# A change to a kernel

A Trainium2 kernel in Tile. Each change is traced through the code before it is run; then its result is given, and at the end why.

## The inputs

From the reference program:

~~~python
D_MODEL = 1024
BATCH = 1
SEQ = 512
DEPTH = 2
N_MIXERS = 4
DN_ALPHA = (2.0 * DEPTH) ** 0.25
DN_BETA = (8.0 * DEPTH) ** -0.25
LN_EPS = 1e-5
GDN_HEADS = 8
GDN_DK = D_MODEL // GDN_HEADS
GDN_DV = D_MODEL // GDN_HEADS
GDN_CONV = 4
GDN_CHUNK = 64
RET_HEADS = 4
RET_DK = D_MODEL // RET_HEADS
RET_DV = 2 * D_MODEL // RET_HEADS
RET_CHUNK = 128
RET_ROPE_BASE = 10000.0
GMLP_CHUNK = 128
GMLP_WIDTH = 2 * D_MODEL
GMLP_GROUPS = 8
SB_HEADS = 16
SB_DH = D_MODEL // SB_HEADS
SB_BLOCK = 128
FFN_HIDDEN = ((8 * D_MODEL // 3 + 255) // 256) * 256
FFN_CONV = 3
F32 = jnp.float32
DEPTH_2 = 1
HG_HEADS = 4
HG_HD = 128
HG_WIDTH = HG_HEADS * HG_HD
HG_CHUNK = 64
NSA_HEADS = 8
NSA_KV_HEADS = 2
NSA_HD = 64
NSA_GROUP = NSA_HEADS // NSA_KV_HEADS
NSA_WIDTH = NSA_HEADS * NSA_HD
NSA_KV_WIDTH = NSA_KV_HEADS * NSA_HD
N_BRANCH = 3
CMP_BLOCK = 32
CMP_STRIDE = 16
CMP_HIDDEN = 256
SLC_BLOCK = 64
SLC_TOPK = 16
SLC_Q_CHUNK = 64
WIN = 512
WIN_Q_BLOCK = 128
ROPE_DIM = NSA_HD // 4
def setup_inputs(seed=0):
    out = dict(first_inputs(seed))
    for name, value in second_inputs(seed + 1).items():
        if name != "x":
            out[name + "_2"] = value
    return out
def setup_inputs(seed=0):
    import zlib
    import numpy as np
    out = dict(_drawn_inputs(seed))
    spreads = {}
    factors = {'cond_b': 8.0,
     'ada_b': 4.429,
     'ffn_conv_b': 8.0,
     'gdn_norm_w': 8.0,
     'norm1_g_2': 6.833,
     'hg_norm_g_2': 22.073,
     'q_norm_g_2': 93.804,
     'k_norm_g_2': 30.593,
     'pe_cmp_2': 200.0,
     'norm2_g_2': 20.198,
     'conv_b_2': 20.775}
    for name, (base, spread) in spreads.items():
        noise = np.random.default_rng([zlib.crc32(name.encode()), seed]).standard_normal(out[name].shape)
        drawn = base * np.exp(spread * noise) if base else spread * noise
        out[name] = __import__('jax').numpy.asarray(drawn.astype(out[name].dtype))
    for name, factor in factors.items():
        out[name] = (out[name] * factor).astype(out[name].dtype)
    return out
~~~

## The kernel

This version passes the check below. Parts that the changes do not touch are left out, as marked.

~~~python
import math
from contextlib import ExitStack
from functools import partial
from itertools import chain, product
import numpy as np
import concourse.bass as bass
import concourse.tile as tile
from concourse import mybir
from concourse._compat import with_exitstack
import concourse._compat as _compat
def _warn_once_fixed(msg, *args, **kwargs):
    kwargs.pop("level", None)
# ... lines 13 to 23 left out
OP = mybir.AluOpType
AX = mybir.AxisListType
PSUM = bass.MemoryType.PSUM
P = 128
T = 512
D = 1024
# ... lines 30 to 105 left out
def kernel_body(ctx: ExitStack, tc: tile.TileContext, a, out: bass.AP):
    nc = tc.nc
    SP = nc.sync
    strict = [False]
# ... lines 110 to 125 left out
    V, A, G, PE = [Engine(e) for e in (nc.vector, nc.scalar, nc.gpsimd, nc.tensor)]
# ... lines 127 to 129 left out
    cpool = ctx.enter_context(tc.tile_pool(name="cpool", bufs=1))
    wpool = ctx.enter_context(tc.tile_pool(name="wpool", bufs=1))
    apool = ctx.enter_context(tc.tile_pool(name="apool", bufs=1))
    tpool = ctx.enter_context(tc.tile_pool(name="tpool", bufs=1))
    psum = ctx.enter_context(tc.tile_pool(name="psum", bufs=1, space=PSUM))
    table = [None, None, [], None, None, None, None, None]
    SETS = {AF.Exp: "natural_log_exp_and_others", AF.Ln: "natural_log_exp_and_others", AF.Silu: "silu_and_others",
            AF.Sin: "silu_and_others"}
    def act(o, i, func, **kw):
        name = SETS.get(func)
        if name is None:
            return A.activation(o, i, func, **kw)
        use_set(name)
        r = A.activation(o, i, func, **kw)
        nosync(r, table[1])
        table[2].append(r)
        return r
# ... lines 147 to 152 left out
    UK = 2
    NA, NZ, NB, NT, NQ, NS = 48, 8, 3, 6, 10, 12
    def at(dt=F32, name="at"):
        return apool.tile([P, T], dt, name=name, tag="a", bufs=NA)
# ... lines 157 to 160 left out
    def tt(name="tt"):
        return tpool.tile([P, T], F32, name=name, tag="t", bufs=NT)
    def qt(name="qt", dt=F32):
        return tpool.tile([P, P], dt, name=name, tag="q", bufs=NQ)
    def sm(name="sm", n=64):
        return tpool.tile([P, 64], F32, name=name, tag="s", bufs=NS)[:, :n]
# ... lines 167 to 178 left out
        t_ = cpool.tile([P, n], F32, name="c_" + name)
# ... lines 180 to 196 left out
    ones = cpool.tile([P, P], F32, name="ones")
# ... lines 198 to 204 left out
        t_ = cpool.tile([P, 1], F32, name=name)
# ... lines 206 to 209 left out
    for half, src in ((0, vec), (1, vecb)):
# ... lines 211 to 219 left out
        raw = wpool.tile([P, UK, 256], F32, name="wr", tag="wr", bufs=4)[:, :nk]
# ... lines 221 to 247 left out
        PE.matmul(ps, w[0], h[0], start=first, stop=False)
        PE.matmul(ps, w[0], h[1], start=False, stop=False)
# ... lines 250 to 257 left out
        for _ in dense_gen(*args, **kw):
            pass
    later = []
    ALL, HALF = slice(0, T), [slice(0, T // 2), slice(T // 2, T)]
    def dense_gen(hs, src, groups, evac, feed=None, split_last=False, late_low=False, mid=None):
# ... lines 263 to 265 left out
        def products(k, cells, ts=ALL, own=False):
# ... lines 267 to 328 left out
    def dense_tm(hs, src, cols, evac, feed=None):
        kt = len(hs) if feed is None else 8
        ps = [psp("mmt") if feed and i in (1, 2) else mmp("mmt") for i in range(4)]
        for k0 in range(0, kt, UK):
# ... lines 333 to 353 left out
    def split(src, pool=None, names=("hh", "hl")):
# ... lines 355 to 357 left out
        table[5] = V.tensor_sub(lo, src, hi)
        return hi, lo
    def affine_split(src, ca, cb, eng=None):
        hi, lo = at(F32R, "hh"), at(F32R, "hl")
        f = tt("hf")
        if eng is A:
            act(f, src, AF.Identity, bias=cb, scale=ca)
        else:
            V.tensor_scalar(f, src, ca, cb, op0=OP.mult, op1=OP.add)
        act(hi, src, AF.Identity, bias=cb, scale=ca)
        table[3] = V.tensor_sub(lo, f, hi)
        return hi, lo
    first = []
    def feed_split(hs, k0, src, ca, cb, half=None, inner=()):
        if k0:
            for j in (k0, k0 + 1):
                hs.append(affine_split(src(j), ca(j), cb(j), A if j % 2 >= 2 else None))
            return
        if half == 0:
            first[:] = [[at(F32R, "hh") for _ in range(2)], [at(F32R, "hl") for _ in range(2)]]
            hs += list(zip(*first))
        ts = HALF[half]
        his, los = [[x[:, ts] for x in f] for f in first]
        f = tt("hf")
        fs = [f[:, t_] for t_ in HALF]
        x0 = src(0, ts)
        table[4] = V.tensor_scalar(his[0], x0, ca(0), cb(0), op0=OP.mult, op1=OP.add)
        for f in inner[:1]:
            f()
        V.tensor_scalar(fs[0], x0, ca(0), cb(0), op0=OP.mult, op1=OP.add)
        V.tensor_sub(los[0], fs[0], his[0])
        x1 = src(1, ts)
        table[7] = act(his[1], x1, AF.Identity, bias=cb(1), scale=ca(1))
        for f in inner[1:]:
            f()
        V.tensor_scalar(fs[1], x1, ca(1), cb(1), op0=OP.mult, op1=OP.add)
        table[3] = V.tensor_sub(los[1], fs[1], his[1])
    def rsqrt_newton(dst, y0, v, eps, tmp):
        V.scalar_tensor_tensor(tmp, y0, -0.5, y0, op0=OP.mult, op1=OP.mult)
        V.scalar_tensor_tensor(tmp, v, eps, tmp, op0=OP.add, op1=OP.mult)
        V.scalar_tensor_tensor(dst, tmp, 1.5, y0, op0=OP.add, op1=OP.mult)
    X = cpool.tile([P, 8, T], F32, name="X")
# ... lines 400 to 403 left out
    def rows_to_cols(ps, nblk, dst, bias, nq=4):
        sb = tt("rowsb")
        act(sb[:, :nblk * P], ps[:, :nblk * P], AF.Copy)
# ... lines 407 to 409 left out
        V.tensor_tensor(dst.rearrange("p (q b) -> p b q", b=nblk),
                        pt[:, :nblk * P].rearrange("p (b r) -> p b r", b=nblk)[:, :, 0:P:P // nq],
                        bias.rearrange("p (q b) -> p b q", b=nblk), op=OP.add)
    pc = psp("pc")
    for k in range(8):
        if k < 3:
            cw = bt(name="cw")
        elif k < 5:
# ... lines 418 to 421 left out
        else:
            cw = [zt(name="cw") for _ in range(2)]
            for hf in range(2):
                SP.dma_start(cw[hf], a["cond_w"][k * P:(k + 1) * P, hf * T:(hf + 1) * T])
        ck = col("c", k).to_broadcast([P, 32])
# ... lines 427 to 433 left out
    def first_loads(b):
        for k in range(8):
            aws[b, k] = at(name="aw")
            SP.dma_start(aws[b, k].rearrange("p (u n) -> p u n", u=2),
                         a["ada_w"][0, k * P:(k + 1) * P, :2 * D].rearrange("p (u n) -> p u n", u=2)[
# ... lines 439 to 448 left out
    def first_x(b):
        for k in (2 * b, 2 * b + 1):
# ... lines 451 to 455 left out
            act(X[:, k], px, AF.Copy)
        if b:
            acc = aws[b, 0]
            nosync(V.tensor_scalar(acc, acc, ecol[:, 0:1], None, op0=OP.mult), table[3])
            for k in range(1, 8):
                V.scalar_tensor_tensor(acc, aws[b, k], ecol[:, k:k + 1], acc, op0=OP.mult, op1=OP.add)
    def first_sum(b):
        pa = psp("pa")
        for k in range(1 if b else 8):
            for u in range(2):
                PE.matmul(pa[64 * u:64 * u + 64, :256],
                          ones[:, :64] if b else ecol[:, k:k + 1].to_broadcast([P, 64]),
# ... lines 468 to 470 left out
        act(aws[b][:, :256], pa[:, :256], AF.Copy)
    def first_rows(b, hs):
# ... lines 473 to 480 left out
        for k in (2 * b, 2 * b + 1):
            hs.append(affine_split(X[:, k], sc1[:, k:k + 1], mod[0][:, k:k + 1]))
    sc1 = sm("sc1", 8)
    jobs, late, done, cnt, pace = [], [], [], [0], [1, None]
    def paced(ins):
        if pace[1] is not None:
# ... lines 487 to 489 left out
    def ada_jobs(w, e, m, bname, vecs):
        for v in vecs:
            for n in (2 * v, 2 * v + 1):
                acc = []
                for k0 in range(0, 8, 2):
                    jobs.append((w, e, m, bname, n, k0, acc))
    def ada_step():
        if jobs:
# ... lines 498 to 500 left out
            late.append((jobs.pop(0), aw))
        if len(late) > 1 or (late and not jobs):
            (w, e, m, bname, n, k0, acc), aw = late.pop(0)
            if k0 == 0:
                acc.append(wpool.tile([P, T], F32, name="adacc", tag="adacc", bufs=2))
# ... lines 506 to 509 left out
            if k0 == 6:
                done.append(acc[0])
                if n % 2:
                    v, ps = n // 2, psp("pad")
                    for j in range(8):
                        PE.matmul(ps[:, j:j + 1], done[j // 4][:, j % 4 * P:j % 4 * P + P], ones[:, :1], start=True,
                                  stop=True)
                    V.tensor_tensor(m[:, v * 8:(v + 1) * 8], ps[:, :8], col(bname, v * 8, 8), op=OP.add)
                    done.clear()
    def tick():
        if quiet[0]:
            return
        cnt[0] += 1
        if cnt[0] % pace[0] == 0:
            ada_step()
    def ada_finish():
        while jobs or late:
            ada_step()
    def out_x():
        for i in range(4):
            for hf in range(2):
                po = psp("po")
                for k in range(4):
                    PE.transpose(po[:, k * P:(k + 1) * P], X[:, hf * 4 + k, i * P:(i + 1) * P], ident)
                ob = tt("ob")
                if hf:
                    V.tensor_copy(ob, po)
                else:
                    act(ob, po, AF.Copy)
                SP.dma_start(out[0, i * P:(i + 1) * P, hf * T:(hf + 1) * T], ob)
    def plus1(dst, src):
        V.tensor_scalar(dst, src, 1.0, None, op0=OP.add)
    def residual_norm(hs, src, gcol, more=None):
        s1, s2, m0 = tt("s1"), tt("s2"), tt("m0")
        st = {}
        def square(j, ts=ALL):
            if ts.start == 0:
                st[j] = s2 if j == 0 else tt("sq")
            act(st[j][:, ts], X[:, j, ts], AF.Square)
            return st[j]
        def shift():
            pm = psp("pm")
            PE.matmul(pm, ones, s1, start=True, stop=True)
            act(m0, pm, AF.Copy, scale=1.0 / 512)
            for i in range(4, 8):
                G.tensor_tensor(X[:, i], X[:, i], m0, op=OP.subtract)
        def squares(i):
            if i == 0:
                V.scalar_tensor_tensor(s1, m0, -4.0, s1, op0=OP.mult, op1=OP.add)
# ... lines 559 to 565 stand in the diff
            for ts in HALF:
                p = st["p", ts.start] = psp("pst").rearrange("p (a t) -> p a t", a=2)
                PE.matmul(p[:, 0], ones, s1[:, ts], start=True, stop=False)
                PE.matmul(p[:, 1], ones, s2[:, ts], start=False, stop=False)
        def evac(j, ps, ts=ALL):
            if ts.start and j == 6:
# ... lines 572 to 577 stand in the diff
            elif j in (2, 3, 4, 5):
                G.tensor_tensor(s1, s1, X[:, j], op=OP.add)
            if j == 3:
                later.append([1, shift])
                for i in range(4):
                    later.append([2 + i, partial(squares, i)])
            if j < 4:
                return
            sq = square(j, ts)
            if j in (4, 5):
                V.tensor_add(s2, s2, sq)
            if j == 5:
                later.append([2, sums])
            if j > 5:
# ... lines 592 to 601 stand in the diff
        def central(half):
            ts = HALF[half]
            if not half:
                for t_, n in ((dl, "dl"), (var, "var"), (y0, "y0")):
                    t_.append(tt(n))
                d2.append(st[7])
                z.append(st[6])
            p = st["p", ts.start]
            act(d2[0][:, ts], p[:, 0], AF.Square, scale=1.0 / D)
            act(dl[0][:, ts], p[:, 0], AF.Copy, scale=1.0 / D)
        def start(half):
            ts = HALF[half]
            p = st["p", ts.start]
            V.scalar_tensor_tensor(var[0][:, ts], p[:, 1], 1.0 / D, d2[0][:, ts], op0=OP.mult, op1=OP.subtract)
            act(y0[0][:, ts], var[0][:, ts], AF.Ln, bias=eps_l)
            if half:
                sub(G, 0, ts)
                sub(G, 1, ts)
        def sub(eng, j, ts):
            eng.tensor_tensor(X[:, j, ts], X[:, j, ts], dl[0][:, ts], op=OP.subtract)
        def estimate(half):
            ts = HALF[half]
            y, t_ = y0[0][:, ts], d2[0][:, ts]
            r = act(y, y, AF.Exp, scale=-0.5)
# ... lines 626 to 638 stand in the diff
            if not more:
                V.scalar_tensor_tensor(X[:, 0, ts], t_, 1.5, z[0][:, ts], op0=OP.add, op1=OP.mult)
        def final(half):
            ts = HALF[half]
            y, t_ = y0[0][:, ts], d2[0][:, ts]
            V.scalar_tensor_tensor(y, t_, 1.5, y, op0=OP.add, op1=OP.mult)
            if not half:
                sub(G, 3, ts)
                return
            for j in (2, 3):
                sub(G, j, ts)
            for j in range(4, 8):
                sub(G, j, ALL)
        dense_fm(hs, src, [[(g * 256, g)] for g in range(4)], evac, split_last=True)
        return (central, start, estimate, improve, final), y0[0], dl[0]
    def gain_cols(l, s):
        g1 = sm("g1", 8)
        V.tensor_scalar(g1, mod[l][:, s * 8:s * 8 + 8], 1.0 / ALPHA, 1.0 / ALPHA, op0=OP.mult, op1=OP.add)
        return g1
    def after_norm(norm, l, which, ml, sc, sh):
        (sums, start, estimate, improve, final), y0, _ = norm
        o = (2 * l + which) * 8
        g, b = col("ln_g", o, 8), col("ln_b", o, 8)
        ca, cb = sm("ca", 8), sm("cb", 8)
        V.scalar_tensor_tensor(ca, mod[ml][:, sc * 8:sc * 8 + 8], 1.0, g, op0=OP.add, op1=OP.mult)
        V.scalar_tensor_tensor(cb, mod[ml][:, sc * 8:sc * 8 + 8], 1.0, b, op0=OP.add, op1=OP.mult)
        V.tensor_add(cb, cb, mod[ml][:, sh * 8:sh * 8 + 8])
        def affine():
            for j in range(8):
                r = G.tensor_scalar(X[:, j], X[:, j], g[:, j:j + 1], b[:, j:j + 1], op0=OP.mult, op1=OP.add)
                nosync(r, table[3])
        def scaled(j, ts=ALL):
            if j == 0:
                improve(ts.start > 0)
                return X[:, j, ts]
            if j == 1:
                final(ts.start > 0)
            r = V.tensor_mul(X[:, j, ts], X[:, j, ts], y0[:, ts])
            if j > 1:
                nosync(r, table[4])
            return X[:, j, ts]
        hs = []
        def feed(k0, half=None):
            if k0 == 0:
                strict[0] = 2
                if half:
                    estimate(1)
            feed_split(hs, k0, scaled, lambda j: ca[:, j:j + 1], lambda j: cb[:, j:j + 1], half,
                       () if half else (partial(sums, 1), partial(start, 1)))
            strict[0] = False
# ... lines 689 to 691 left out
    def conv(ps, dst, taps, bias=None):
        K = len(taps)
        if bias is None:
            act(dst, ps, AF.Identity, scale=taps[K - 1])
        else:
            act(dst, ps, AF.Identity, scale=taps[K - 1], bias=bias)
# ... lines 698 to 700 left out
    def ffn(l, hs, feed, more=None, aside=None):
        gate = {}
        hid, hidb = {}, {}
        def ev(tag, ps):
# ... lines 705 to 711 left out
            def u1():
# ... lines 713 to 718 left out
                hid[j] = split(gate[j], (at, lambda *_: hl), ("uh", "ul"))
# ... lines 720 to 726 left out
        g2 = gain_cols(l, 5)
        return residual_norm([hid[j] for j in range(22)], a["ffn_down"][l], g2, more)
    def gdn(hs, feed, mid):
# ... lines 730 to 739 left out
        def ev(tag, ps):
# ... lines 741 to 744 left out
            st = {}
            def s0():
                st["a"] = tt("gacc")
                conv(ps, st["a"], taps((8, 0, 16)[kind] + h))
            def s1():
                acc = d = st["a"]
# ... lines 751 to 754 left out
                st["pt"] = transposed(d)
            def s2():
                pt = st["pt"]
# ... lines 758 to 767 left out
        dense_fm(hs, w, [[(1024, 0), (1280, 1), (1536, 2)], [(1792, 3)]], ev, feed, mid=mid)
        pab = mmp("pab")
        for k0 in range(0, 8, 4):
            abw = wpool.tile([P, UK, 256], F32, name="wr", tag="wr", bufs=4).rearrange(
                "p a b -> p (a b)").rearrange("p (k n) -> p k n", k=4)
# ... lines 773 to 782 left out
        act(par[:16, 2:3], par[:16, 1:2], AF.Exp)
        V.tensor_scalar(par[:16, 2:3], par[:16, 2:3], -1.0, None, op0=OP.mult)
        u, e1, sp = tt("abu"), tt("abe"), tt("abs")
        act(u[:16], pab[:16], AF.Identity, bias=par[:16, 0:1], scale=misc[:16, 0:1])
        V.scalar_tensor_tensor(e1[:16], u[:16], -1.0, u[:16], op0=OP.mult, op1=OP.min)
        act(e1[:16], e1[:16], AF.Exp)
        act(e1[:16], e1[:16], AF.Ln, bias=1.0)
# ... lines 790 to 804 left out
        act(beta, lb, AF.Exp)
        act(egc, gc, AF.Exp)
# ... lines 807 to 809 left out
        act(eglast, glast, AF.Exp)
        rr = cpool.tile([P, 64], F32, name="rr")
        rk, rq = rr[:, :32], rr[:, 32:]
        def l2norm(o):
            ln = sm("lnr", 32)
            act(ln, ssq[:, o:o + 32], AF.Ln, bias=eps_r)
            V.tensor_scalar(ln, ln, -0.5, None, op0=OP.mult)
            y0, tm = sm("y0", 32), sm("tm", 32)
            act(y0, ln, AF.Exp)
            rsqrt_newton(rr[:, o:o + 32], y0, ssq[:, o:o + 32], eps_r, tm)
# ... lines 820 to 823 left out
        act(brg, row1, AF.Exp)
        V.tensor_scalar(brg, brg, -1.0, None, op0=OP.mult)
        V.tensor_sub(kdec, glast, gc)
        act(kdec, kdec, AF.Exp)
        V.tensor_mul(kdec, kdec, rk)
        rc = qt("rc")
        for i, v in enumerate((row1, gc)):
# ... lines 831 to 840 left out
        def decayed(h, lhs, rhs, roff, dst):
# ... lines 842 to 848 left out
            for c in range(4):
                cs = slice(c * P, c * P + P)
                PE.matmul(pk[:, cs], lhs[:, cs], rhs[:, cs], start=True, stop=True)
            for c in range(4):
                j = h * 4 + c
                cs = slice(c * P, c * P + P)
# ... lines 855 to 891 left out
        def four(f, lhs, rhs):
            pq = psp("pq")
            for c in range(4):
                cs = slice(c * P, c * P + P)
# ... lines 896 to 927 left out
        S = [Sg[:, h * P:(h + 1) * P] for h in range(8)]
# ... lines 929 to 932 left out
        def gated_norm(c):
            cs = slice(c * P, c * P + P)
            ro, tm = sm("ro", 8), sm("rtm", 8)
# ... lines 936 to 955 left out
            def gated(h):
                def f():
# ... lines 958 to 960 left out
                    if c == 3:
                        res.append(split(zT[h]))
# ... lines 963 to 966 left out
        def step(c, h):
            cs, j, h0 = slice(c * P, c * P + P), h * 4 + c, h // 4 * 4
            d = {}
            def s0():
                if h == h0 and c < 3:
                    pk = psp("pkt")
                    for u in range(h0, h0 + 4):
                        PE.transpose(pk[:, (u - h0) * P:(u - h0 + 1) * P], kT[u][:, cs], ident)
                    kts[c, h0] = tt("kt")
                    act(kts[c, h0], pk, AF.Copy)
# ... lines 977 to 982 left out
                p1, p2 = mmp("sc1"), psp("sc2")
                d["p"] = [p1[:, :P], p1[:, P:2 * P], p1[:, 2 * P:3 * P], p2[:, :P], p2[:, P:2 * P]]
                if c == 0:
                    d["rp"] = vt[h][:, cs]
                else:
                    ro_ = kts["r", h0]
                    PE.matmul(d["p"][0], kT[h][:, cs], S[h], start=True, stop=True)
                    PE.matmul(d["p"][3], qT[h][:, cs], S[h], start=True, stop=True)
                    d["rp"], d["oi"] = ro_[:, 0, h - h0], ro_[:, 1, h - h0]
                    V.scalar_tensor_tensor(d["rp"], d["p"][0], brg[:, j:j + 1], vt[h][:, cs], op0=OP.mult, op1=OP.add)
                    act(d["oi"], d["p"][3], AF.Copy, scale=egc[:, j:j + 1])
            def s1():
                PE.matmul(d["p"][1], VT[h][:, cs], d["rp"], start=True, stop=True)
# ... lines 996 to 999 left out
                act(d["vn"], d["p"][1], AF.Copy)
            def s2():
                if c < 3:
                    PE.matmul(d["p"][2], kts[c, h0][:, (h - h0) * P:(h - h0 + 1) * P], d["vs"], start=True, stop=True)
                    if c == 0:
                        V.tensor_copy(S[h], d["p"][2])
                    else:
                        V.scalar_tensor_tensor(S[h], S[h], eglast[:, j:j + 1], d["p"][2], op0=OP.mult, op1=OP.add)
                PE.matmul(d["p"][4], Aq[h][:, cs], d["vn"], start=True, stop=True)
                if c == 0:
                    act(O[c, h], d["p"][4], AF.Copy)
# ... lines 1011 to 1016 left out
        strict[0] = True
        norms = []
        for t in range(len(steps) + 2):
# ... lines 1020 to 1026 left out
            if t >= 9 and (t - 9) % 8 == 0:
                norms.append(gated_norm((t - 9) // 8))
# ... lines 1029 to 1032 left out
        strict[0] = False
        return res
    def retention(hs, feed):
# ... lines 1036 to 1039 left out
        gam = [bt(name="gam") for _ in range(2)]
# ... lines 1041 to 1043 left out
        R, held = {}, {}
        def ev_qk(j, ps):
# ... lines 1046 to 1048 left out
            p1, p2 = held.pop(j - 1), held.pop(j)
            d1, d2 = at(name="rq1"), at(name="rq2")
            m2, m4 = tt("m2"), tt("m4")
            V.tensor_mul(d1, p1, rot[:, 0])
            V.tensor_mul(m2, p2, rot[:, 1])
            G.tensor_tensor(d1, d1, m2, op=OP.subtract)
            V.tensor_mul(d2, p1, rot[:, 1])
            V.tensor_mul(m4, p2, rot[:, 0])
            G.tensor_tensor(d2, d2, m4, op=OP.add)
# ... lines 1058 to 1063 left out
        for h in range(4):
            tiles = [at(name="AT") for _ in range(2)]
# ... lines 1066 to 1076 left out
        def ev_v(cc):
            def f(i, ps):
                h, hf = cc // 2, cc % 2
                if hf == 0:
                    vv[i, h] = at(name="rv")
                act(vv[i, h][:, hf * 256:hf * 256 + 256], ps, AF.Copy)
# ... lines 1083 to 1092 left out
        for h in range(4):
            o = []
            st, mv, rsd, tm = sm("bst", 24), sm("bmv", 8), sm("brs", 4), sm("btm", 4)
            for i in range(4):
# ... lines 1097 to 1099 left out
                V.bn_stats(st[:, 6 * i:6 * i + 6], po)
                V.bn_aggr(mv[:, 2 * i:2 * i + 2], st[:, 6 * i:6 * i + 6])
                oi = tt("ro")
                act(oi, po, AF.Copy)
                o.append(oi)
            act(rsd, mv[:, 1:8:2], AF.Ln, bias=eps_r)
            act(rsd, rsd, AF.Exp, scale=-0.5)
            rsqrt_newton(rsd, rsd, mv[:, 1:8:2], eps_r, tm)
            for i in range(4):
                V.tensor_scalar(o[i], o[i], mv[:, 2 * i:2 * i + 1], rsd[:, i:i + 1], op0=OP.subtract, op1=OP.mult)
            for d in range(4):
# ... lines 1111 to 1114 left out
                V.tensor_mul(g, g, pt)
                res.append(split(g))
        return res
    def rms_split(gname, sc, sh, pr):
        ca = sm("ca", 8)
        V.scalar_tensor_tensor(ca, mod[2][:, sc * 8:sc * 8 + 8], 1.0, col(gname, 0, 8), op0=OP.add, op1=OP.mult)
        var, y0, tm = tt("var"), tt("y0"), tt("tm")
        hs = []
        def row(j, ts=ALL):
            t_ = tt("xr")
            r = V.tensor_mul(t_[:, ts], X[:, j, ts], y0[:, ts])
            if j > 1:
                nosync(r, table[4])
            return t_[:, ts]
        def feed(k0, half=None):
            if k0 == 0:
                ts = HALF[half]
                act(var[:, ts], pr[half], AF.Copy, scale=1.0 / D)
                act(y0[:, ts], pr[half], AF.Ln, bias=eps_r, scale=1.0 / D)
                table[6] = act(y0[:, ts], y0[:, ts], AF.Exp, scale=-0.5)
                rsqrt_newton(y0[:, ts], y0[:, ts], var[:, ts], eps_r, tm[:, ts])
            feed_split(hs, k0, row, lambda j: ca[:, j:j + 1], lambda j: mod[2][:, sh * 8 + j:sh * 8 + j + 1], half)
        return hs, feed
    def norm_norm():
        g, b = col("ln_g", 24, 8), col("ln_b", 24, 8)
        cs_ = qt("nncols")[:, :64].rearrange("p (a b) -> p a b", a=8)
        g2, gb, b2, ca, gca, bca = [cs_[:, i] for i in range(6)]
        tot, sc_ = cs_[:, 6], cs_[:, 7]
        V.tensor_mul(g2, g, g)
        V.tensor_mul(gb, g, b)
        V.tensor_mul(b2, b, b)
        for i, x in enumerate((g2, gb, b2)):
            V.tensor_reduce(tot[:, i:i + 1], x, axis=AX.X, op=OP.add)
        pc_ = psp("pnn")
        PE.matmul(pc_[:, :3], ones, tot[:, :3], start=True, stop=True)
        V.tensor_scalar(sc_[:, 0:1], pc_[:, 0:1], -1.0 / D, None, op0=OP.mult)
        V.tensor_scalar(sc_[:, 1:2], pc_[:, 1:2], -2.0 / D, None, op0=OP.mult)
        V.tensor_scalar(sc_[:, 3:4], pc_[:, 2:3], 1.0 / D, 1e-6, op0=OP.mult, op1=OP.add)
        V.tensor_scalar(b2, g2, 2.0, sc_[:, 0:1], op0=OP.mult, op1=OP.add)
        V.tensor_scalar(gb, gb, 2.0, sc_[:, 1:2], op0=OP.mult, op1=OP.add)
        S = [at(name="nn%d" % i) for i in range(3)]
        p = []
        def more(j, sq, ts=ALL):
            if j == 4:
                ada_finish()
# ... lines 1160 to 1166 stand in the diff
                    V.scalar_tensor_tensor(S[i][:, ts], x[:, ts], w[:, j:j + 1], S[i][:, ts], op0=OP.mult, op1=OP.add)
            if j == 7:
# ... lines 1169 to 1190 stand in the diff
                V.tensor_mul(f, X[:, j, ts], yy[:, ts])
                V.scalar_tensor_tensor(f, f, gca[:, j:j + 1], c, op0=OP.mult, op1=OP.add)
# ... lines 1193 to 1217 stand in the diff
        def evac(j, ps, ts=ALL):
            V.scalar_tensor_tensor(X[:, j, ts], ps[:, ts], mod[2][:, gi * 8 + j:gi * 8 + j + 1], X[:, j, ts],
                                   op0=OP.mult, op1=OP.add)
            if squares is None:
                return
            if ts.start == 0:
                sqs[j] = s2 if j == 0 else tt("sq")
            sq = sqs[j]
            act(sq[:, ts], X[:, j, ts], AF.Square)
            if 0 < j < 6:
                V.tensor_add(s2, s2, sq)
            if j == 5:
                def sums():
                    for t_ in HALF:
                        squares.append(psp("prms")[:, t_])
                        PE.matmul(squares[-1], ones, s2[:, t_], start=True, stop=False)
                later.append([1, sums])
            if j > 5:
                PE.matmul(squares[ts.start > 0], ones, sq[:, ts], start=False, stop=j == 7)
        return dense_gen(hs, src, [[(g * 256, g)] for g in range(4)], evac, split_last=squares is not None)
    def residual2(*args):
        for _ in residual_gen(*args):
            pass
    def ffn2(hs, feed):
        gate, hid, hidb = {}, {}, {}
        def taps(j):
            return [col("conv_w_2", t_ * 44 + j) for t_ in range(3)], col("conv_b_2", j)
        def ev(tag, ps):
            j = tag % 64
            acc = tt("facc")
            def g1():
                gate[j] = acc
                act(acc, acc, AF.Silu)
            def u2():
                if 8 <= j < 14:
                    if j % 2 == 0:
                        hidb[0] = bt(F32R, "ulb")
                    hl = hidb[0][:, j % 2]
                else:
                    hl = (zt if j >= 14 else at)(F32R, "ul")
                hid[j] = split(gate[j], (at, lambda *_: hl), ("uh", "ul"))
            if tag < 64:
                return [lambda: conv(ps, acc, *taps(j)), g1]
            return [lambda: conv(ps, acc, *taps(22 + j)),
                    lambda: G.tensor_tensor(gate[j], gate[j], acc, op=OP.mult), u2]
# ... lines 1263 to 1267 left out
    def rope_tables():
# ... lines 1269 to 1274 left out
        V.tensor_tensor(ang, posf.unsqueeze(2).to_broadcast([P, 4, 8]), inv.unsqueeze(1).to_broadcast([P, 4, 8]),
# ... lines 1276 to 1278 left out
        V.tensor_scalar(rn, rn, magic, None, op0=OP.subtract)
# ... lines 1280 to 1285 left out
        V.tensor_scalar(rn, rc, math.pi, None, op0=OP.is_gt)
# ... lines 1287 to 1294 left out
        paced(SP.dma_start(gq, a["q_norm_g_2"].to_broadcast([P, 64])))
        paced(SP.dma_start(gk, a["k_norm_g_2"].rearrange("o b d -> o (b d)").to_broadcast([P, 192])))
        V.tensor_scalar(gq, gq, 0.125, None, op0=OP.mult)
        return rs, rc, gq, gk
    def gate_bounds():
# ... lines 1300 to 1302 left out
        paced(V.tensor_tensor(ltm, l0, l1, op=OP.max))
        V.tensor_sub(lb, l0, ltm)
        V.tensor_sub(olb, l1, ltm)
        act(lb, lb, AF.Exp)
        act(olb, olb, AF.Exp)
# ... lines 1308 to 1311 left out
        act(lnolb, olb, AF.Ln)
        return lb, olb, lnolb
    def mixer2(hs, feed):
# ... lines 1315 to 1319 left out
        def ev_h(tag, ps):
            kind, h = tag // 8, tag % 8
            if kind == 0:
                z, e = tt("hz"), tt("he")
                hk[h], hb[h] = at(name="hk"), at(name="hb")
                def s0():
                    act(z, ps, AF.Copy)
                    V.scalar_tensor_tensor(e, z, -1.0, z, op0=OP.mult, op1=OP.min)
                    act(e, e, AF.Exp)
                def s1():
                    act(e, e, AF.Ln, bias=1.0)
                    V.scalar_tensor_tensor(e, z, 0.0, e, op0=OP.min, op1=OP.subtract)
                    V.tensor_sub(hk[h], e, z)
                def s2():
                    act(hk[h], hk[h], AF.Exp, bias=lnolb[:, h:h + 1])
                    act(e, e, AF.Exp)
                def s3():
                    act(e, e, AF.Ln, bias=lb[:, h:h + 1], scale=olb[:, h:h + 1])
                    V.tensor_tensor_scan(hb[h], keep, e, 0.0, op0=OP.mult, op1=OP.add)
                return [s0, s1, s2, s3]
            elif kind == 1:
# ... lines 1341 to 1349 left out
        def ev_kv(br):
            def f(i, ps):
# ... lines 1352 to 1355 left out
                act(K[i][:, br * P:(br + 1) * P], ps[:, :P], AF.Copy)
                if br == 0:
                    act(K[i][:, 384:], ps[:, P:], AF.Copy)
                else:
                    act(VV[i][:, br - 1, :, 0:64], ps[:, P:].rearrange("p (g d) -> p g d", g=2), AF.Copy)
                if br == 2:
                    sq = tt("nsq")
                    G.tensor_tensor(sq[:, :384], K[i][:, :384], K[i][:, :384], op=OP.mult)
                    V.tensor_reduce(ssk[:, i * 6:i * 6 + 6], sq[:, :384].rearrange("p (n d) -> p n d", d=64),
                                    axis=AX.X, op=OP.add)
            return f
        def ev_q(hf):
            def f(i, ps):
                if hf == 0:
                    Q[i] = at(name="nQ")
                act(Q[i][:, hf * 256:(hf + 1) * 256], ps, AF.Copy)
                if hf == 1:
                    sq = tt("nsq")
                    G.tensor_tensor(sq, Q[i], Q[i], op=OP.mult)
                    V.tensor_reduce(ssq_[:, i * 8:i * 8 + 8], sq.rearrange("p (n d) -> p n d", d=64),
                                    axis=AX.X, op=OP.add)
            return f
        def nsa_norm(ss, r_):
            n = ss.shape[1]
            V.tensor_scalar(ss, ss, 1.0 / 64, None, op0=OP.mult)
            act(r_, ss, AF.Ln, bias=eps_r)
            act(r_, r_, AF.Exp, scale=-0.5)
            rsqrt_newton(r_, r_, ss, eps_r, sm("ntm", n))
        def rope(x3, n, i):
            cb = rc[:, i, :].unsqueeze(1).to_broadcast([P, n, 8])
            sb = rs[:, i, :].unsqueeze(1).to_broadcast([P, n, 8])
# ... lines 1387 to 1396 left out
        for hf in range(2):
            dense_tm(hs, w, [2048 + hf * 256], [ev_q(hf)])
        pg = mmp("png")
        for k0 in range(0, 8, 4):
            gw = wpool.tile([P, UK, 256], F32, name="wr", tag="wr", bufs=4).rearrange(
                "p a b -> p (a b)").rearrange("p (k n) -> p k n", k=4)
# ... lines 1403 to 1409 left out
        act(gz[:32], pg[:32], AF.Copy)
        dense_fm(hs, w, [[(512, 0), (768, 1)]], ev_h)
        V.scalar_tensor_tensor(ge[:32], gz[:32], -1.0, gz[:32], op0=OP.mult, op1=OP.min)
        act(ge[:32], ge[:32], AF.Exp)
        act(ge[:32], ge[:32], AF.Ln, bias=1.0)
        V.scalar_tensor_tensor(ge[:32], gz[:32], 0.0, ge[:32], op0=OP.min, op1=OP.subtract)
        act(ge[:32], ge[:32], AF.Exp)
# ... lines 1417 to 1498 left out
        for hf in range(2):
# ... lines 1500 to 1503 left out
        def compress():
            nonlocal kc
            for kv in range(2):
                for g in range(2):
                    y = yts[kv][:, g * 256:(g + 1) * 256]
                    for half in range(2):
                        o = xk[kv][half][:, :, g * 32:g * 32 + 31]
                        yy = y[:, half * 8:half * 8 + 248].rearrange("p (n l) -> p l n", l=8)
# ... lines 1512 to 1516 left out
            for k0 in range(0, 16, 2):
                raw = []
                for kv in range(2):
                    raw.append(wpool.tile([P, UK, 256], F32, name="wr", tag="wr", bufs=4))
# ... lines 1521 to 1535 left out
            for kv in range(2):
                w2.append(wpool.tile([P, UK, 256], F32, name="wr", tag="wr", bufs=4)[:, :, :128].rearrange(
# ... lines 1538 to 1558 left out
        def hgrn_head(h):
# ... lines 1560 to 1564 left out
            def job(l):
# ... lines 1566 to 1568 left out
                def s0():
                    x = d[l] = tt("hx")
                    b2 = b.rearrange("p (n w) -> p n w", w=2 * m)
# ... lines 1572 to 1582 left out
                def s3():
                    pl = d["p", l] = mmp("hpl")
                    for c in range(4):
                        cs = slice(c * P, c * P + P)
# ... lines 1587 to 1592 left out
            def state():
# ... lines 1594 to 1606 left out
                def s3():
                    pt = mmp("hpt")
                    for c in range(3):
                        cs = slice(c * P, c * P + P)
                        PE.transpose(pt[:, cs], d["ke"][:, cs], ident)
                    act(d["ke"][:, :384], pt[:, :384], AF.Copy)
                def s4():
                    pS = mmp("hpS")
                    for c in range(3):
                        cs = slice(c * P, c * P + P)
                        PE.matmul(pS[:, cs], d["ke"][:, cs], hv[c][:, h * P:(h + 1) * P], start=True, stop=True)
                    S = d["S"] = at(name="hS")
                    V.tensor_copy(S[:, :P], pS[:, :P])
                    for c in (1, 2):
                        cs = slice(c * P, c * P + P)
# ... lines 1622 to 1624 left out
            def out():
                ss, r_, tm = sm("hss", 4), sm("hr", 4), sm("htm", 4)
                def o0():
                    d["po"] = mmp("hpo")
                    for c in range(4):
                        cs = slice(c * P, c * P + P)
# ... lines 1631 to 1636 left out
                def o1():
                    for c in range(4):
                        cs = slice(c * P, c * P + P)
# ... lines 1640 to 1647 left out
                def o5():
                    for c in range(4):
                        cs = slice(c * P, c * P + P)
# ... lines 1651 to 1686 left out
        st = {}
# ... lines 1688 to 1824 left out
        strict[0] = STRICT
        for n_, _ in enumerate(compress()):
            next(hd, None)
        side = chain(hd, residual_gen(lambda: [hout[h] for h in range(4)], a["w_out_2"][0], 2))
        for _ in attention(score):
            next(side, None)
        for _ in side:
            pass
        strict[0] = False
        return nout
    hs = []
# ... lines 1836 to 1850 left out
    hs = gdn(hs, feed, mid)
    y0 = residual_norm(hs, a["gdn_w_out"], gain_cols(0, 2))
    ada_finish()
    hf = after_norm(y0, 0, 0, 0, 4, 3)
# ... lines 1855 to 1857 left out
    y0 = ffn(0, *hf)
    ada_finish()
    hf = after_norm(y0, 0, 1, 1, 1, 0)
    ada_jobs(a["ada_w"][1], ecol, mod[1], "ada_b1", range(2, 6))
    ada_jobs(a["w_ada_2"][0], e2col, mod[2], "b_ada_2", range(6))
    hs = retention(*hf)
    y0 = residual_norm(hs, a["ret_w_out"], gain_cols(1, 2))
    hf = after_norm(y0, 1, 0, 1, 4, 3)
    more, finish = norm_norm()
    pace[0] = 2
    tables = []
    ys = ffn(1, *hf, more, lambda: tables.extend(rope_tables()))
    hs = mixer2(*finish(*ys))
# ... lines 1871 to 1877 left out
def build(inputs):
# ... lines 1879 to 1882 left out
    parts = []
# ... lines 1884 to 1902 left out
~~~

## The check

Each version is built for the chip and then run in the instruction-level simulator with its race detector on. The run must end, and the outputs must be finite and agree with the reference within bounds. A version can fail by a data race, a semaphore race, a deadlock, NaN or inf, wrong values, a read of memory that it has not written, or a refusal by the build. The simulator fills memory that was never written with NaN and refuses most reads of bytes that still belong to an earlier tile. Tile gives a tile its slot at its first write; tiles of one tag take their slots in the order in which the code first writes them, while other ready work may be reordered; a deadlock over slots is found when the kernel is built.

## Change 1, to the kernel above

~~~diff
--- before.py
+++ after.py
@@ -559,7 +559,7 @@
             paced(V.tensor_sub(X[:, i], X[:, i], m0))
             sq = square(i)
             if more:
-                more(i, sq)
+                more[0](i, sq)
             if i:
                 V.tensor_add(s2, s2, sq)
         def sums():
@@ -572,6 +572,8 @@
                 strict[0] = 2
                 central(0)
                 start(0)
+                if more:
+                    more[1](0, dl[0])
             V.scalar_tensor_tensor(X[:, j, ts], ps[:, ts], gcol[:, j:j + 1], X[:, j, ts], op0=OP.mult, op1=OP.add)
             if j == 1:
                 G.tensor_tensor(s1, X[:, 0], X[:, 1], op=OP.add)
@@ -592,10 +594,13 @@
                 p = st["p", ts.start]
                 PE.matmul(p[:, 0], ones, X[:, j, ts], start=False, stop=False)
                 PE.matmul(p[:, 1], ones, sq[:, ts], start=False, stop=j == 7)
-            if more:
-                more(j, sq, ts)
             if ts.start and j == 6:
                 estimate(0)
+            elif ts.start and more:
+                more[2](0, y0[0])
+                more[0](6, st[6], ts)
+            if more and not (ts.start and j == 6):
+                more[0](j, sq, ts)
             if ts.start and j == 7:
                 strict[0] = False
         d2, dl, var, y0, z = [], [], [], [], []
@@ -626,13 +631,15 @@
             if not half:
                 table[6] = r
             if not half:
-                sub(V, 0, ts)
-                sub(V, 1, ts)
+                sub(G if more else V, 0, ts)
+                sub(G if more else V, 1, ts)
                 sub(G, 2, ts)
             if not more:
                 G.tensor_tensor(z[0][:, ts], X[:, 0, ts], y, op=OP.mult)
             V.scalar_tensor_tensor(t_, y, -0.5, y, op0=OP.mult, op1=OP.mult)
             V.scalar_tensor_tensor(t_, var[0][:, ts], eps_l, t_, op0=OP.add, op1=OP.mult)
+            if more:
+                final(half)
         def improve(half):
             ts = HALF[half]
             y, t_ = y0[0][:, ts], d2[0][:, ts]
@@ -1160,7 +1167,10 @@
                 V.scalar_tensor_tensor(ca, mod[2][:, 8:16], 1.0, col("norm1_g_2", 0, 8), op0=OP.add, op1=OP.mult)
                 V.tensor_mul(gca, ca, g)
                 V.tensor_mul(bca, ca, b)
-            for i, (x, w) in enumerate(((sq, g2), (X[:, j], b2), (X[:, j], gb))):
+            xw = ((sq, g2), (X[:, j], b2), (X[:, j], gb))
+            for i, (x, w) in enumerate(xw):
+                if j == 7 and ts.start:
+                    continue
                 if j == 0:
                     V.tensor_scalar(S[i], x, w[:, :1], None, op0=OP.mult)
                 else:
@@ -1169,22 +1179,35 @@
                 if ts.start == 0:
                     p.extend([mmp("pn") for _ in range(3)])
                 for i in range(3):
-                    PE.matmul(p[i][:, ts], ones, S[i][:, ts], start=True, stop=True)
+                    if ts.start:
+                        x, w = xw[i]
+                        PE.matmul(p[i][:, ts], w[:, j:j + 1].to_broadcast([P, P]), x[:, ts], start=True, stop=False)
+                for i in range(3):
+                    PE.matmul(p[i][:, ts], ones, S[i][:, ts], start=not ts.start, stop=True)
+        def parts(half, *xs):
+            return [x[:, HALF[half]] for x in xs]
+        def rms_u(half, dl):
+            u, dl_, p0, p1 = parts(half, S[0], dl, *p[:2])
+            V.tensor_mul(u, p1, dl_)
+            V.tensor_sub(u, p0, u)
+        def rms_v(half, y0):
+            if not half:
+                ys[:] = [at(name="y1"), at(name="yy")]
+            u, v, y0_, y1_, p2 = parts(half, S[0], S[1], y0, ys[0], p[2])
+            V.tensor_mul(v, u, y0_)
+            V.tensor_add(v, v, p2)
+            V.scalar_tensor_tensor(v, v, 1.0 / D, y0_, op0=OP.mult, op1=OP.mult)
+            act(y1_, v, AF.Ln, bias=sc_[:, 3:4])
+            act(y1_, y1_, AF.Exp, scale=-0.5)
+        ys = []
         def finish(stats, y0, dl):
-            sums, start, estimate, _, final = stats
-            y1, yy = at(name="y1"), at(name="yy")
+            central, start, estimate, _, final = stats
+            y1, yy = ys
             hs = []
-            def rms(ts):
-                u, v, tm, y0_, y1_ = [x[:, ts] for x in (S[0], S[1], S[2], y0, y1)]
-                V.tensor_mul(u, p[1][:, ts], dl[:, ts])
-                V.tensor_sub(u, p[0][:, ts], u)
-                V.tensor_mul(v, u, y0_)
-                V.tensor_add(v, v, p[2][:, ts])
-                V.scalar_tensor_tensor(v, v, 1.0 / D, y0_, op0=OP.mult, op1=OP.mult)
-                act(y1_, v, AF.Ln, bias=sc_[:, 3:4])
-                act(y1_, y1_, AF.Exp, scale=-0.5)
+            def rms_end(half):
+                v, tm, y0_, y1_, yy_ = parts(half, S[1], S[2], y0, y1, yy)
                 rsqrt_newton(y1_, y1_, v, sc_[:, 3:4], tm)
-                V.tensor_mul(yy[:, ts], y0_, y1_)
+                V.tensor_mul(yy_, y0_, y1_)
             def row(j, f, ts):
                 c = tt("nc")[:, ts]
                 act(c, y1[:, ts], AF.Identity, bias=mod[2][:, j:j + 1], scale=bca[:, j:j + 1])
@@ -1193,25 +1216,32 @@
             def feed(k0, half=None):
                 ts = ALL if half is None else HALF[half]
                 if k0 == 0:
+                    strict[0] = 2
                     if half:
-                        sums(1)
-                        start(1)
                         estimate(1)
-                    final(half)
-                    rms(ts)
+                        rms_v(1, y0)
+                    rms_end(half)
+                fs = []
                 for j in (k0, k0 + 1):
                     if not half:
                         hs.append((at(F32R, "hh"), at(F32R, "hl")))
-                    f = tt("hf")[:, ts]
-                    row(j, f, ts)
-                    table[7] = act(hs[j][0][:, ts], f, AF.Copy)
+                    fs.append(tt("hf")[:, ts])
+                    row(j, fs[-1], ts)
+                    table[7] = act(hs[j][0][:, ts], fs[-1], AF.Copy)
+                if half == 0:
+                    central(1)
+                    start(1)
+                for j, f in zip((k0, k0 + 1), fs):
                     table[4] = table[5] = V.tensor_sub(hs[j][1][:, ts], f, hs[j][0][:, ts])
+                if half == 0:
+                    rms_u(1, dl)
+                strict[0] = False
                 if k0 == 6:
                     for j in range(8):
                         nosync(G.tensor_tensor(X[:, j], X[:, j], y0, op=OP.mult), table[5])
                         G.tensor_scalar(X[:, j], X[:, j], g[:, j:j + 1], b[:, j:j + 1], op0=OP.mult, op1=OP.add)
             return hs, feed
-        return more, finish
+        return (more, rms_u, rms_v), finish
     def residual_gen(hs, src, gi, squares=None):
         s2 = tt("s2") if squares is not None else None
         sqs = {}
~~~

### Trace

1. Hunks, in order.
   - `squares`: `more` becomes a tuple, called as `more[0]`.
   - `evac`, j=6 second half: adds `more[1](0, dl[0])`. This is `rms_u`, on `S[0]` and banks `p[0]`, `p[1]`.
   - `evac` tail: `more[0](6, …)` for the second half moves to j=7, after `more[2](0, y0[0])`, which is `rms_v`.
   - `estimate`: subtractions go to G when `more`, and `final(half)` is appended.
   - `more`: j=7 second half skips the V sums and adds three broadcast matmuls into `p[i]`.
   - `finish`: `rms` splits into `rms_u`, `rms_v` and `rms_end`. `y1`, `yy` (tag "a") are made earlier.
   - `feed`: two `hf` tiles (tag "t") are collected in `fs` before the subtractions. `central(1)`, `start(1)` and `rms_u(1)` come forward, and `strict[0] = 2` is set.
   - Return value: `(more, rms_u, rms_v), finish`.

2. Call shapes. `more, finish = norm_norm()` hands the tuple through `ffn` to `residual_norm`. All uses there are `more[0]`, `more[1]`, `more[2]` or truth tests, and calls without it test false. `y1, yy = ys` runs inside `finish`, after `rms_v(0)` has done `ys[:] = …`. Names are consistent.

3. Are the new matmuls correct? For j=7, second half, `w[:, 7:8].to_broadcast([P, P])` times `x[:, ts]` gives the sum over k of w[k]·x[k,n] in every output row. That equals `ones` times the product the V operation used to make. A broadcast stationary operand already occurs with `ecol`.
   - Flags: the first matmul has `start=True, stop=False`; the second has `start=not ts.start`, False. The Trainium skill states that the start flag clears the bank's written bits but not its data, so the completed first half of `p[i]` survives and the second matmul adds to its own columns.
   - `S[i]` second half then holds j=0..6, because `more[0](6, st[6], ts)` comes first. Each term is counted once.

4. Does `rms_u(0)` damage `S[0]`? It writes columns 0..255, whose last other reader is the first-half `ones` matmul. Later `more` calls touch columns 256..511. `p[0]`, `p[1]` are read there by V with at most one PSUM input: `tensor_mul(u, p1, dl_)`, `tensor_sub(u, p0, u)`. Legal.

5. Is `d2` safe? `d2` is `st[7]`. `central(0)` writes its first half after the j=7 first-half readers. The second half is written by `square(7, ts)`, read by the stats matmul and the new `p[0]` matmul, and overwritten only in `central(1)`, later in the code. Tracked dependencies order these.

6. Mean subtraction coverage. First half: j=0,1,2 in `estimate(0)`, 3 in `final(0)`. Second half: 0,1 in `start(1)`, 2,3 in `final(1)`. Then 4..7 over ALL in `final(1)`, after `more` has used X6 and X7. Each element is subtracted once, and `row(0)`, `row(1)` read X0, X1 after it.

7. `y0` refinement: `final(0)` now runs within `estimate(0)`, and `rms_v(0)` follows it. In the second half `estimate(1)` includes `final(1)` and `rms_v(1)` comes after. `rms_end` then uses `v` in `S[1]`. Values agree with the old order.

8. Tag "t" slots in `feed(0, 0)`. `NT` is 6. Which tiles are live on entry?
   - `d2` (=`st[7]`, made by `tt("sq")`): still to be used by `central(1)` through `final(1)`.
   - `dl`: used by `central(1)` through `final(1)`.
   - `var`: used by `start(1)` and `estimate(1)`.
   - `y0`: used until k0=6.
   `estimate(1)` is issued only in the `half` = 1 call. `s1`, `s2`, `m0`, `st[6]` have had their last access. Four are held and two are free.

9. First writes, in code order: `nc0` (by `act(c, …)`), `hf0` (by `V.tensor_mul(f, …)`), `nc1`, `hf1`.
   - `nc0` and `hf0` take slots 5 and 6.
   - `scalar_tensor_tensor(f, f, …, c)` for j=0 ends `nc0`; `nc1` takes slot 5.
   - `hf1` needs a seventh slot. `nc1` is freed only by the j=1 `scalar_tensor_tensor`, which follows the write of `hf1`. `hf0` is freed only after `V.tensor_sub(hs[0][1]…, f, …)`.

10. The old loop put that `tensor_sub` before the next `row`, so six slots sufficed. The new code places it after both rows. Can the scheduler bring it forward? It first-writes `hl0`, tag "a". In the new code the "a" first writes run `hh0` (act j=0), `hh1` (act j=1), `hl0`, `hl1`. First writes of one tag keep code order, so `hl0` comes after `hh1`. `hh1` reads `hf1`. So `hf1` waits for the subtraction, the subtraction waits for `hh1`, and `hh1` waits for `hf1`: a cycle independent of the engine queue.

11. Could another slot open? `var` or `d2` would end if `central(1)`, `start(1)` and `estimate(1)` ran ahead of the j=1 `tensor_mul`. Those operations need no `hf1` and no new tile, so free reordering could in principle release `var`. Against this stands `strict[0] = 2`, set at the head of this block and cleared only after `rms_u(1)`. It is a switch read by the `Engine` wrapper, whose lines are left out. Its use around hand-ordered sequences suggests that it keeps an engine's program order. If it does, `start(1)`'s V operation also stands behind the blocked `tensor_mul`, and the escape is shut. This last link rests on the flag's evident purpose, not on a printed line.

12. Remaining places. For `half` = 1, `estimate(1)` precedes the rows, so `var`, `d2` and `dl` can be released first and two `hf` plus `nc` fit. At k0≥2 only `y0` is held, so they fit. `y1`, `yy` add two "a" tiles earlier: about 30 for `hid` and 3 for `S` are visible against 48, so there is room.

13. Weighing: arithmetic, accumulation flags and overwrites all close. The open fault is the slot cycle in the first `feed` call, with four statistics tiles plus `hf0` and `nc1` filling six slots while `hf1` waits on a subtraction placed after it. It would be met while building, before any value exists. The residual doubt is the unseen strict mode and how far the scheduler runs ahead. The forecast is a deadlock over tag "t".

Verdict before the run: it deadlocks (chance of passing: 29 in 100).

### Result

The version deadlocked.

~~~text
DeadlockException: Deadlock detected!
Tile wr_14790 (needed by I-14791, InstDMACopy from kernel.py::221) is waiting for a slot of tag 'wr' (without tag= or offset=, a tile's tag is its name) of pool 'wpool' (bufs=4); all of that tag's slots are held by wr_14618, wr_14624, wr_14696, wr_14702.
Tile hf_14491 (needed by I-14494, InstTensorTensor from kernel.py::116) is waiting for a slot of tag 't' of pool 'tpool' (bufs=6); all of that tag's slots are held by dl_14416, hf_14483, nc_14492, sq_14391, var_14417, y0_14418.
If the tiles on a line above must be live at the same time, raise bufs= for their tag or give some of them another tag.
  line 1930, in kernel: nc, arrays = build(inputs)
  line 1925, in build: with _tile.TileContext(nc) as tc:
~~~

## Trying a fix

Steps 8 to 11 found it. `hf_14491`, the second row's tile, waits while `dl_14416`, `sq_14391` (the `d2` tile), `var_14417`, `y0_14418`, `hf_14483` and `nc_14492` fill tag 't' (bufs=6). The deferred subtractions need room for both rows; two 256-column rows fit one tile, as `feed_split` has them.

~~~diff
--- before.py
+++ after.py
@@ -1222,9 +1222,9 @@
                         rms_v(1, y0)
                     rms_end(half)
-                fs = []
+                fs, pair = [], tt("hf") if k0 == 0 else None
                 for j in (k0, k0 + 1):
                     if not half:
                         hs.append((at(F32R, "hh"), at(F32R, "hl")))
-                    fs.append(tt("hf")[:, ts])
+                    fs.append(tt("hf")[:, ts] if pair is None else pair[:, HALF[j]])
                     row(j, fs[-1], ts)
                     table[7] = act(hs[j][0][:, ts], fs[-1], AF.Copy)
~~~

The first call now holds four statistics tiles, one shared `hf` and one `nc`: six of six. `nc1` takes the slot of `nc0`, whose last reader comes earlier, so the cycle is gone. The rows use disjoint columns, and each is read only where written. Calls at k0 of 2 or more keep two tiles beside `y0`. No space is added. The count has no slack, and a fault in the reordered statistics or strict ordering could still show; passing is favoured. Chance of passing: 77 in 100.

The patched version passed the check.

The run confirms that six slots suffice once the two half rows share one `hf`. The patched version passed the whole check, though it was not run on a chip. The patch cures the fault for the check and keeps the deferred subtractions and the early `central(1)`, `start(1)` and `rms_u(1, dl)`. In exchange, both rows' columns hold one slot until the second subtraction. Tag "t" has no spare slot in the first call.

## Why change 1 failed

The rule that decides the case comes with the check's description: tiles of one tag are first written in code order. It binds tag "a" as well as tag "t", so the deferred subtraction, which first-writes `hl0`, cannot pass `hh1`.

Before the change each row's `V.tensor_sub` stood inside the loop, ahead of the next row's first write, and let that row's `hf` go in time.

On a chip. The build stops while the instructions are being ordered, so no program exists and nothing reaches a chip.

The trace in hindsight. The real cause was reached. Steps 8 to 10 decided it, and the message confirms them.

Step 11 rested on a guess: that `strict[0] = 2` stops `start(1)` and `estimate(1)` from running ahead. The message shows `var` and `sq` still held, so that escape did not open; it does not show why, and the `Engine` wrapper is left out.

Step 12's "about 30 for `hid`" matches the branch printed in `ffn2`; the corresponding lines of `ffn` are left out. The failing build never got through the later calls of step 12. The patched version passed with them, its call for `half` = 1 using the shared `hf`, and its pass also bears out steps 3 to 7 on values.

To carry over. When a change moves a temporary's last reader behind the next loop trip, recount its tag's slots at that trip, adding every tile still awaited by work placed later. Check whether first-write order in another tag stops the reader from coming forward.
